# A change to a kernel

A Trainium2 kernel in raw Bass. Each change is traced through the code before it is run; then its result is given, and at the end why.

## The inputs

From the reference program:

~~~python
D_MODEL = 1024
BATCH = 1
SEQ = 512
DEPTH = 1
MIX_WIDTH = D_MODEL
MOBA_WIDTH = MIX_WIDTH // 2
MOBA_HEAD_DIM = 64
MOBA_HEADS = MOBA_WIDTH // MOBA_HEAD_DIM
MOBA_BLOCK = 256
MOBA_TOPK = 3
QUERY_CHUNK = 128
GDN_WIDTH = MIX_WIDTH - MOBA_WIDTH
GDN_HEAD_DIM = 128
GDN_HEADS = GDN_WIDTH // GDN_HEAD_DIM
GDN_CONV = 4
GDN_CHUNK = 64
IN_SPLITS = (MOBA_WIDTH,) * 4 + (GDN_WIDTH,) * 4 + (GDN_HEADS, GDN_HEADS)
IN_WIDTH = sum(IN_SPLITS)
RMS_EPS = 1e-6
NEG_INF = -1e30
A_HEADS = 4
A_DK = 128
A_DV = 128
A_CHUNK = 64
A_QK_W = A_HEADS * A_DK
A_V_W = A_HEADS * A_DV
B_HEADS = 8
B_KV_GROUPS = 2
B_HPG = B_HEADS // B_KV_GROUPS
B_HEAD_DIM = 64
B_Q_W = B_HEADS * B_HEAD_DIM
B_KV_W = B_KV_GROUPS * B_HEAD_DIM
CMP_LEN = 32
CMP_STRIDE = 16
CMP_HIDDEN = 256
SEL_LEN = 64
SEL_TOPK = 16
WINDOW = 512
Q_BLOCK = 128
FORCE_SCORE = 1e4
NEG = -1e30
ROPE_THETA = 500000.0
ROT_DIM = B_HEAD_DIM // 4
D_FF = 4 * D_MODEL
EPS = 1e-6
N_IN = int(sum(IN_SIZES))
def setup_inputs(seed=0):
    out = dict(first_inputs(seed))
    for name, value in second_inputs(seed + 1).items():
        if name != "x":
            out[name + "_2"] = value
    return out
def setup_inputs(seed=0):
    import zlib
    import numpy as np
    out = dict(_drawn_inputs(seed))
    spreads = {}
    factors = {'norm1_g_2': 5.4,
     'lb_param_2': 2.814,
     'hgrn_norm_g_2': 8.0,
     'cmp_pe_k_2': 8.0,
     'cmp_pe_v_2': 38.128,
     'cmp_w1_k_2': 2.87,
     'cmp_w2_k_2': 2.875,
     'norm2_g_2': 14.184,
     'final_g_2': 7.791}
    for name, (base, spread) in spreads.items():
        noise = np.random.default_rng([zlib.crc32(name.encode()), seed]).standard_normal(out[name].shape)
        drawn = base * np.exp(spread * noise) if base else spread * noise
        out[name] = __import__('jax').numpy.asarray(drawn.astype(out[name].dtype))
    for name, factor in factors.items():
        out[name] = (out[name] * factor).astype(out[name].dtype)
    return out
~~~

## The kernel

This version passes the check below. Parts that the changes do not touch are left out, as marked.

~~~python
from contextlib import ExitStack
import numpy as np
import concourse.bass as bass
from concourse import mybir
F32 = mybir.dt.float32
F32R = mybir.dt.float32r
I32 = mybir.dt.int32
ALU = mybir.AluOpType
ACT = mybir.ActivationFunctionType
AX = mybir.AxisListType.X
P = 128
T = 512
NT = T // P
D = 1024
KD = D // P
NC = 512
EPS = 1e-6
BIG = 1e30
H1, DH = 8, 64
HG, DG = 4, 128
N_CMP, CMP_C = 31, 32
N_GATE = 24
FF = 4096
LEVELS = (1, 2, 4, 8, 16, 32, 64)
HG_CHUNK = 64
UPS = 4
# ... lines 27 to 31 left out
GATE_SLABS = 4
BR_UNITS = 8
# ... lines 34 to 36 left out
U_DZ = U_D1 + UPS * D1_SLABS
# ... lines 38 to 40 left out
U_AI = U_B2 + UPS * B2_SLABS
U_Q2 = U_AI + UPS
U_GATE = U_Q2 + UPS * Q2_SLABS
U_BR = U_GATE + UPS * GATE_SLABS
U_O2 = U_BR + BR_UNITS
U_FF = U_O2 + UPS * O2_SLABS
SLAB_D1 = 1
SLAB_DZ = SLAB_D1 + D1_SLABS
# ... lines 49 to 51 left out
SLAB_AI = SLAB_B2 + B2_SLABS
SLAB_Q2 = SLAB_AI + 1
SLAB_GATE = SLAB_Q2 + Q2_SLABS
SLAB_BR = SLAB_GATE + GATE_SLABS
SLAB_O2 = SLAB_BR + 4
SLAB_FF = SLAB_O2 + O2_SLABS
SLABS_HALF = FF1_SLABS + 2
U_HALF = UPS * FF1_SLABS + 2 * FF2_UNITS
N_UNITS = U_FF + FF_HALVES * U_HALF
RING = 4
PARTS = 2
def _columns(parts):
    at, out = 0, {}
    for name, n in parts:
        out[name] = (at, at + n)
        at += n
    return out, at
CONST_COLS, N_CONST = _columns(
    [("ident", P), ("tri", P), ("ones", P), ("future", P), ("rope_swap", P)]
# ... lines 71 to 73 left out
PARAM_COLS, N_PARAM = _columns(
    [("norm_pre", KD), ("norm1", KD), ("norm2", KD), ("conv", 48), ("gdn_norm", 1), ("hgrn_norm", 1),
     ("lb", 8), ("a_log", HG), ("dt_bias", HG)])
def constant_table():
    c = np.zeros((P, N_CONST), np.float32)
    def put(name, value):
        a, b = CONST_COLS[name]
        c[:, a:b] = value
    row, col = np.arange(P)[:, None], np.arange(P)[None, :]
    put("ident", row == col)
    put("tri", row <= col)
    put("ones", 1.0)
    put("future", np.where(col >= row, 0.0, -BIG))
    swap = np.zeros((P, P), np.float32)
    for g in (0, DH):
        for d in range(8):
            swap[g + d + 8, g + d] = -1.0
            swap[g + d, g + d + 8] = 1.0
    put("rope_swap", swap)
    for s in LEVELS:
        put(f"level{s}", (col // (2 * s) == row // (2 * s)) & (col // s % 2 == 1) & (row // s % 2 == 0))
    dist = row + (T - P) - np.arange(T)[None, :]
    put("alibi", np.where(dist >= 0, 0.5 * dist, BIG))
    put("causal", np.where(dist >= 0, 0.0, BIG))
    t = np.arange(NT)[None, :, None] * P + np.arange(P)[:, None, None]
    cc = np.arange(CMP_C)[None, None, :]
    seen = (16 * cc + 31 <= t) & (cc < N_CMP)
    put("cmp_hide", np.where(seen, 0.0, BIG).reshape(P, -1))
    put("cmp_keep", seen.reshape(P, -1))
    inv = (500000.0 ** (-np.arange(0, 16, 2) / 16)).astype(np.float32)
    d = np.arange(P) % DH
    put("inv_freq", np.where(d < 16, inv[d % 8], 0.0)[:, None])
    return c
def slab_units(w):
    k, n = w.shape
    w = np.pad(w, ((0, 0), (0, NC - n))) if n < NC else w
    return w.reshape(k // (2 * P), 2, P, NC).transpose(0, 2, 1, 3).reshape(-1, P, 2 * NC)
def by_partition(v):
    return v.reshape(-1, P).T
def two_blocks(nc, units, consts, params, x, w_ba, norm_post, final_g, positions, pe_kv, w1_kv, w2_kv, out):
    ctx = ExitStack()
    base = (nc.sbuf_base + 31) // 32 * 32
    KB = 1024
    def sb(name, shape, dtype, at):
        return nc.alloc_sbuf_tensor_at(name, shape, dtype, offset=base + int(at * KB))
    with ctx:
        def sem(name):
            return ctx.enter_context(nc.semaphore(name))
        C = sb("consts_sb", [P, N_CONST], F32, 0)
        R = sb("rstd_row", [P, T], F32, 11.5)
        PAR = sb("params_sb", [P, N_PARAM], F32, 14)
        SMALL = sb("small", [P, 384], F32, 14.5)
# ... lines 126 to 128 left out
        X = sb("residual", [P, NT, D], F32, 48)
        ht_hi = sb("ht_hi", [P, KD, T], F32R, 64)
        ht_lo = sb("ht_lo", [P, KD, T], F32R, 80)
        def const(name):
            a, b = CONST_COLS[name]
            return C[:, a:b]
        def param(name, k=0, n=1):
            a = PARAM_COLS[name][0] + k
            return PAR[:, a:a + n]
        ident = const("ident")
        PB = sb("feature_major", [P, 20, T], F32, 96)
        PA = sb("token_major", [P, 3, NT, NC], F32, 136)
# ... lines 141 to 148 left out
        KM = sb("gdn_k_tok", [P, HG, NT, DG], F32, 160)
        VM = sb("gdn_v_tok", [P, HG, NT, DG], F32, 168)
        GO = sb("gdn_out", [P, NT, HG, DG], F32, 112)
        g_names = ("KT", "TG", "IB", "EG", "DEC", "AT", "INT", "QD", "KBG", "KDEC", "VB", "U", "TI", "S")
        G = {n: sb(f"gdn_{n}", [P, HG, DG], F32, 176 + 2 * i) for i, n in enumerate(g_names)}
# ... lines 154 to 156 left out
        kz = sb("k_padded", [P, 4, 2, T], F32, 96)
        q_st1 = sb("q_staged", [P, 2, T], F32, 192)
        pr1 = sb("probs", [P, 4, T], F32, 180)
        pt1 = sb("probs_t", [P, 2, T], F32, 188)
        alibi = [sb("alibi_even", [P, T], F32, 176), sb("alibi_odd", [P, T], F32, 200)]
        mixed = sb("mixed", [P, NT, D], F32, 96)
        post_w = sb("norm_post_sb", [P, D], F32, 196)
        acc = [nc.alloc_psum_tensor(f"acc{b}", [P, NC], F32) for b in range(4)]
        aux = [nc.alloc_psum_tensor(f"aux{b}", [P, NC], F32) for b in range(4)]
# ... lines 166 to 176 left out
        dve = sem("dve_step")
# ... lines 178 to 181 left out
        class Steps:
            def __init__(self, eng, semaphore):
                self.eng, self.sem, self.at, self.made = eng, semaphore, 0, 0
            def __call__(self, instruction):
                self.at = self.at + 1
                self.made += 1
                instruction.then_inc(self.sem, 1)
                self.eng.wait_ge(self.sem, self.at)
            def loop(self, count, per, first=0):
                start = self.at
                with self.eng.Fori(first, first + count) as i:
                    self.at = i * per + (start - first * per)
                    before = self.made
                    yield i
                    assert self.made - before == per, (self.made - before, per)
                self.at = start + count * per
        def alone(eng):
            eng.sem_inc(wait_passed, 1)
        def split_product(pe, bank, first_operand, second_operand, start, stop):
            (ah, al), (bh, bl) = first_operand, second_operand
            nc.tensor.matmul(bank, ah, bh, start=start, stop=False)
            nc.tensor.matmul(bank, ah, bl, start=False, stop=False)
            return nc.tensor.matmul(bank, al, bh, start=False, stop=stop)
        def weight_piece(pe, unit, j, b, k0, hi, lo, slab, first, last, tokens_out):
            slot = j % PARTS
            if b == 0:
                pe.wait_ge(w_split, unit + 1)
            if first:
                pe.wait_ge(acc_out[b], slab)
            for kk in range(2):
                k = k0 + kk
                cols = slice(b * P, (b + 1) * P)
                if tokens_out:
                    w = (w_hi[:, slot, kk], w_lo[:, slot, kk])
                    a = (hi[:, k, cols], lo[:, k, cols])
                    done = split_product(pe, acc[b][:], a, w, first and kk == 0, last and kk == 1)
                else:
                    w = (w_hi[:, slot, kk, cols], w_lo[:, slot, kk, cols])
                    a = (hi[:, k], lo[:, k])
                    done = split_product(pe, acc[b][:], w, a, first and kk == 0, last and kk == 1)
            if b == 3:
                done.then_inc(unit_used, 1)
            elif last:
                done.then_inc(acc_ready[b], 1)
        def weight_slab(pe, unit, hi, lo, slab, tokens_out, units=UPS, operand=None):
            for j in range(units):
                if operand is not None:
                    pe.wait_ge(operand[0], operand[1] + (2 * j + 2))
                for b in range(4):
                    weight_piece(pe, unit + j, j, b, 2 * j, hi, lo, slab, j == 0, j == units - 1, tokens_out)
        def slab_in_pieces(pe, unit, hi, lo, slab, tokens_out, units=UPS):
            at = [0]
            def fill(n):
                for p in range(at[0], min(at[0] + n, 4 * units)):
                    j, b = divmod(p, 4)
                    weight_piece(pe, unit + j, j, b, 2 * j, hi, lo, slab, j == 0, j == units - 1, tokens_out)
                at[0] += n
            return fill
        def wait_bank(eng, b, slab, last_unit):
            if b < 3:
                eng.wait_ge(acc_ready[b], slab + 1)
            else:
                eng.wait_ge(unit_used, last_unit + 1)
        def flip_chunk(pe, source, k, n):
            if n >= 4:
                pe.wait_ge(flip_lo, n - 3)
                pe.wait_ge(flip_hi, n - 3)
            for t in range(NT):
                done = nc.tensor.transpose(aux[k % 4][:, t * P:(t + 1) * P], source(t, k), ident)
            done.then_inc(flipped, 1)
        def flip_on_tensor(pe, source, chunks, count):
            for k in range(chunks):
                flip_chunk(pe, source, k, count + k)
        def residual_chunk(t, k):
            return X[:, t, k * P:(k + 1) * P]
        def weight_unit(pe, unit, j, hi, lo, slab, tokens_out, count):
            pe.wait_ge(flip_lo, count + 2 * j + 2)
            for b in range(4):
                weight_piece(pe, unit + j, j, b, 2 * j, hi, lo, slab, j == 0, j == UPS - 1, tokens_out)
# ... lines 261 to 274 left out
        def flip_hi_part(act, hi, chunks, count, weight):
            for k in range(chunks):
                act.wait_ge(flipped, count + k + 1)
                nc.scalar.activation(hi[:, k], aux[k % 4][:], ACT.Copy, scale=weight(k)).then_inc(flip_hi, 1)
        def flip_lo_chunk(eng, hi, lo, k, count, weight):
            eng.wait_ge(flip_hi, count + k + 1)
            nc.vector.scalar_tensor_tensor(out=lo[:, k], in0=aux[k % 4][:], scalar=weight(k),
                                           in1=hi[:, k].bitcast(F32), op0=ALU.mult,
                                           op1=ALU.subtract).then_inc(flip_lo, 1)
        def flip_lo_part(eng, hi, lo, chunks, count, weight):
            for k in range(chunks):
                flip_lo_chunk(eng, hi, lo, k, count, weight)
        FLIP1, FLIP_MIXED = 0, KD
        FLIP2 = FLIP_MIXED + KD
        FLIP_A, FLIP_B = FLIP2 + KD, FLIP2 + KD + 4
        FLIP3 = FLIP_B + 4
        def rsqrt(step, v, y, t):
            step(nc.vector.tensor_scalar(y.bitcast(I32), v.bitcast(I32), -0.5, float(0x5f3759df),
                                         ALU.mult, ALU.add))
            for _ in range(3):
                step(nc.vector.scalar_tensor_tensor(out=t, in0=y, scalar=-0.5, in1=y,
                                                    op0=ALU.mult, op1=ALU.mult))
                step(nc.vector.tensor_tensor(t, t, v, ALU.mult))
                step(nc.vector.scalar_tensor_tensor(out=y, in0=t, scalar=1.5, in1=y,
                                                    op0=ALU.add, op1=ALU.mult))
        def rstd_row(eng, step, rows):
            for t in range(NT):
                done = nc.vector.tensor_scalar(diag[:, t * P:(t + 1) * P], ident, rstd[:, t:t + 1], None, ALU.mult)
                if t < NT - 1:
                    step(done)
            done.then_inc(diag_ready, 1)
            eng.wait_ge(row_summed, rows + 1)
            nc.vector.tensor_copy(R[:], aux[0][:]).then_inc(row_ready, 1)
            eng.wait_ge(row_ready, rows + 1)
        def small(a, n):
            return SMALL[:, a:a + n]
        ff_scale = small(348, 4)
        ss, rstd, tmp4 = small(0, 4), small(4, 4), small(8, 4)
        beta, gcol, ba, rkq, ssq = small(16, 16), small(32, 16), small(48, 32), small(80, 32), small(112, 32)
        eg, egl, dl, c_bk = small(144, 16), small(160, 16), small(176, 16), small(192, 16)
        c_kbg, c_kdec, c_rq = small(208, 16), small(224, 16), small(240, 16)
        half_ss = small(340, 8)
        go_ss, go_rs, t32, nega = small(272, 16), small(288, 16), small(304, 32), small(336, 4)
        nmin, psum_, rs8 = small(0, 16), small(48, 16), small(80, 16)
        q_staged = sem("q_staged")
        scored = sem("scored")
        biased = sem("biased")
        probs = sem("probs_ready")
        probs_flipped = sem("probs_flipped")
        probs_out = sem("probs_out")
        weighed = sem("weighed")
        values_used = sem("values_used")
        STEPS = H1 * NT
        MOBA, SELECTED, WINDOW = 0, STEPS, 2 * STEPS
        class Banks:
            def __init__(self, scores, flips, values, q_st, pr, pt):
                self.scores, self.flips, self.values = scores, flips, values
                self.q_st, self.pr, self.pt, self.ring = q_st, pr, pt, len(scores)
                self.lag = max(1, self.ring - 2)
        def attention_on_tensor(pe, first, steps, B, keys, values, fill):
            def scores(n):
                if n >= steps:
                    return
                t = n % NT
                if n % 8 == 0:
                    pe.wait_ge(q_staged, first // 8 + n // 8 + 1)
                if n >= B.ring:
                    pe.wait_ge(biased, first + n - B.ring + 1)
                w = (t + 1) * P
                nc.tensor.matmul(B.scores[n % B.ring][:, :w], B.q_st[:, n // 8 % 2, t * P:(t + 1) * P],
                                 keys(n)[:, :w], start=True, stop=True).then_inc(scored, 1)
            def flip(n):
                pe.wait_ge(probs, first + n + 1)
                if n >= len(B.flips):
                    pe.wait_ge(probs_out, first + n - len(B.flips) + 1)
                for j in range(n % NT + 1):
                    done = nc.tensor.transpose(B.flips[n % len(B.flips)][:, j * P:(j + 1) * P],
                                               B.pr[:, n % B.ring, j * P:(j + 1) * P], ident)
                done.then_inc(probs_flipped, 1)
            def weigh(n):
                t = n % NT
                pe.wait_ge(probs_out, first + n + 1)
                back = min(n, len(B.values) - 1)
                pe.wait_ge(values_used, first + n - back + 1)
                for j in range(t + 1):
                    done = nc.tensor.matmul(B.values[n % len(B.values)][:, :DH],
                                            B.pt[:, n % 2, j * P:(j + 1) * P],
                                            values(n, j), start=j == 0, stop=j == t)
                done.then_inc(weighed, 1)
            for n in range(B.ring - 1):
                scores(n)
            for n in range(steps):
                scores(n + B.ring - 1)
                fill(n)
                flip(n)
                if n:
                    weigh(n - 1)
            weigh(steps - 1)
        def attention_on_scalar(act, first, steps, B, beside):
            def move(n):
                w = (n % NT + 1) * P
                act.wait_ge(probs_flipped, first + n + 1)
                nc.scalar.activation(B.pt[:, n % 2, :w], B.flips[n % len(B.flips)][:, :w],
                                     ACT.Copy).then_inc(probs_out, 1)
            for n in range(steps + B.lag):
                if n < steps:
                    w, m = (n % NT + 1) * P, n % 16
                    act.wait_ge(biased, first + n + 1)
                    if n >= 16:
                        act.wait_ge(values_used, first + n - 16 + 2)
                    nc.scalar.activation(B.pr[:, n % B.ring, :w], B.pr[:, n % B.ring, :w], ACT.Exp,
                                         scale=-1.0, bias=nmin[:, m:m + 1],
                                         accum_out=psum_[:, m:m + 1]).then_inc(probs, 1)
                if n >= B.lag:
                    move(n - B.lag)
                beside(n)
        def attention_on_vector(eng, first, steps, B, step, stage, bias, gate, result, beside):
            def staged(pair):
                stage(pair, B.q_st[:, pair % 2]).then_inc(q_staged, 1)
            def negate(n):
                w, m = (n % NT + 1) * P, n % 16
                eng.wait_ge(scored, first + n + 2)
                if n >= B.ring:
                    eng.wait_ge(probs_flipped, first + n - B.ring + 1)
                alone(eng)
                nc.vector.tensor_tensor_reduce(
                    out=B.pr[:, n % B.ring, :w], in0=B.scores[n % B.ring][:, :w], in1=bias(n)[:, T - w:],
                    scale=1.0, scalar=3.0e38, op0=ALU.add, op1=ALU.min,
                    accum_out=nmin[:, m:m + 1]).then_inc(biased, 1)
            def finish(n):
                m = n % 16
                eng.wait_ge(weighed, first + n + 1)
                step(nc.vector.reciprocal(rs8[:, m:m + 1], psum_[:, m:m + 1]))
                op = ALU.mult
                if gate is not None:
                    op = ALU.add
                    step(nc.vector.tensor_tensor(rs8[:, m:m + 1], rs8[:, m:m + 1], gate(n), ALU.mult))
                nc.vector.scalar_tensor_tensor(out=result(n), in0=B.values[n % len(B.values)][:, :DH],
                                               scalar=rs8[:, m:m + 1], in1=result(n),
                                               op0=ALU.mult, op1=op).then_inc(values_used, 1)
            staged(0)
            staged(1)
            for n in range(steps + B.ring):
                if n < steps:
                    negate(n)
                    if n % 8 == 2 and 8 < n < steps - 8:
                        staged(n // 8 + 1)
                if n >= B.ring:
                    finish(n - B.ring)
                beside(n)
        post_in = sem("post_in")
        names = ("x_squares normalized ba_split ba_product ba_row_out ba_flipped ba_tanh ba_in ba_exps "
                 "sp_log conv_done conv_silu k_padded g_flip g_copy g_square g_reduced gate_sums "
                 "gate_cols gate_exps gate_done tg_ready row_sums qk_ready e_ready dec_in dec_ready u0 "
                 "t0 t0_out masked merged x_ready x_out tx_ready solved wt_ready wn_out vn_ready vn_out "
                 "o_ready o_out o_square z_silu mixed_squares post_done go_done ").split()
        on = {n: sem(n) for n in names}
        def as_heads(bank):
            return bank[:].rearrange("p (h t) -> p h t", h=HG)
        def tile_of(buf, first, n):
            return buf[:, first:first + HG, bass.ts(n, P)]
        def heads(column):
            return column.rearrange("p (t h) -> p t h", h=HG)
        def spread(column, n):
            return column.unsqueeze(2).to_broadcast([P, HG, n])
        def each_head(table):
            return table.unsqueeze(1).to_broadcast([P, HG, table.shape[1]])
        moba_banks = Banks([aux[0], aux[1], acc[0], acc[1]], [aux[2], acc[2]], [aux[3], acc[3]], q_st1, pr1, pt1)
        PB2 = sb("feature_major_2", [P, 16, T], F32, 96)
        PA2 = sb("token_major_2", [P, 3, NT, NC], F32, 128)
        VH, AG, VSW = PA2[:, 0], PA2[:, 1], PA2[:, 2]
        YB = sb("y_b", [P, NT, NC], F32, 152)
        OA = sb("hgrn_out", [P, NT, HG, DG], F32, 152)
        hn = ("B", "E", "KD0", "KD1", "KT0", "KT1", "QL0", "QL1", "KL0", "KL1", "KTM", "AM", "SS", "SQ")
        HB = {n: sb(f"hgrn_{n}", [P, T], F32, 160 + 2 * i) for i, n in enumerate(hn)}
        LF = sb("hgrn_log_f", [P, HG, T], F32, 144)
        restart = sb("hgrn_restart", [P, T], F32, 188)
        rope = sb("rope_tables", [P, 2, T], F32, 190)
        rope_t = sb("rope_temp", [P, 2, T], F32, 194)
        pos = sb("positions_sb", [P, T], I32, 202)
        kz2 = sb("k_padded_2", [P, 2, 2, T], F32, 160)
        kc2 = sb("cmp_tokens", [P, 2, 2, T], F32, 198)
        xc = sb("cmp_blocks", [P, 2, 2, 8, 2, CMP_C], F32, 176)
        w1 = sb("cmp_w1", [P, 2, 8, 256], F32, 96)
        w2 = sb("cmp_w2", [P, 2, 2, P], F32, 128)
        hid4 = sb("cmp_hidden_4", [P, 2, 2, 4, CMP_C], F32, 130)
        hid = sb("cmp_hidden", [P, 2, 2, 2, CMP_C], F32, 132)
        pe = sb("cmp_positions", [P, 2, 16], F32, 133)
        kcz = sb("cmp_keys", [P, 2, CMP_C], F32, 133.25)
        sg = sb("branch_gates", [P, NT, N_GATE], F32, 133.5)
        vcz = sb("cmp_values", [P, 2, 4, DH], F32, 134)
        lc = sb("cmp_logits", [P, NT, 8, CMP_C], F32, 184)
        pc = sb("cmp_probs", [P, NT, 8, CMP_C], F32, 188)
        pct = sb("cmp_probs_t", [P, NT, 2, P], F32, 192)
        q_st2 = sb("q_staged_2", [P, 2, T], F32, 168)
        pr2 = sb("probs_2", [P, 2, T], F32, 172)
        pt2 = sb("probs_t_2", [P, 2, T], F32, 176)
        branch_banks = Banks([aux[0], aux[1]], [aux[2]], [aux[3]], q_st2, pr2, pt2)
        gate_a = sb("gate_tanh_a", [P, 8, T], F32, 96)
        gate_b = sb("gate_tanh_b", [P, 8, T], F32, 180)
        ya_hi, ya_lo = sb("ya_hi", [P, 4, T], F32R, 120), sb("ya_lo", [P, 4, T], F32R, 196)
        yb_hi, yb_lo = sb("yb_hi", [P, 4, T], F32R, 112), sb("yb_lo", [P, 4, T], F32R, 160)
        mt_hi, mt_lo = sb("mt_hi", [P, KD, T], F32R, 128), sb("mt_lo", [P, KD, T], F32R, 144)
        TM = sb("merged_b", [P, 2, T], F32, 168)
        ff_hi, ff_lo = sb("ff_hi", [P, 16, T], F32R, 96), sb("ff_lo", [P, 16, T], F32R, 128)
        ff_r, ff_s = sb("ff_relu", [P, 4, T], F32, 176), sb("ff_square", [P, 4, T], F32, 184)
        fin_w = sb("final_sb", [P, D], F32, 192)
        c1, c2, h_ss, h_rs = small(16, 4), small(20, 4), small(32, 16), small(48, 16)
        neg_c1, decs = small(28, 4), (small(24, 4), small(12, 4))
        mn16, sm16 = small(64, 16), small(80, 16)
        names2 = ("x2_squares normalized2 lb_in lb_tanh lb_done h_am gate_th h_th h_f h_lf h_b h_exps h_tail h_et "
                 "h_kl h_ktflip h_ktm h_attn h_kv h_states h_o h_oa h_summed rot_ready rot_used roped "
                 "cmp_moved cmp_blocks hid_out hid4_ready cmp_kv cmp_z c_scores c_shift c_exp c_probs "
                 "c_flip c_flip_out c_values c_out sine m_merged mt_hi_s mt_lo_s x3_squares "
                 "normalized3 square_s ffhi_s fflo_s x4_squares final_s trig_in gate_tanh v_scaled g_silu ya_ready hid_zero ").split()
        for n in names2:
            on[n] = sem(n)
        pos_in, fin_in, pe_in, w2_in = sem("pos_in"), sem("fin_in"), sem("pe_in"), sem("w2_in")
        w1_in = [sem(f"w1_in{j}") for j in range(2)]
        w1_used = sem("w1_used")
        CHUNKS = HG_CHUNK
        def chunked(buf):
            return buf[:].rearrange("p (t c s) -> p t c s", c=2, s=CHUNKS)
        ROPED = (12, 13, 14, 8, 9, 10, 11)
        N_ROPED = len(ROPED)
        def rotate(pe, bank, ch):
            nc.tensor.matmul(bank[:], const("rope_swap"), PB2[:, ch], start=True, stop=True)\
                .then_inc(on["rot_ready"], 1)
        def hgrn_head_on_tensor(pe, h, fill):
            KD, KT, QL, KL = (HB[f"{n}{h % 2}"] for n in ("KD", "KT", "QL", "KL"))
            fill(4)
            if h == 3:
                pe.wait_ge(on["rot_used"], 4)
            if h:
                pe.wait_ge(on["h_ktm"], h)
            pe.wait_ge(on["h_kl"], h + 1)
            for t in range(NT):
                done = nc.tensor.transpose(aux[0][:, t * P:(t + 1) * P], KL[:, t * P:(t + 1) * P], ident)
            done.then_inc(on["h_ktflip"], 1)
            if h:
                pe.wait_ge(on["h_am"], h)
            for t in range(NT):
                a, m, z = t * P, t * P + CHUNKS, (t + 1) * P
# ... lines 518 to 546 left out
        def pe_second(pe):
# ... lines 548 to 560 left out
            for kv in range(2):
# ... lines 562 to 564 left out
                for ab in range(2):
                    pe.wait_ge(w1_in[ab], 16 * (kv + 1))
                    for hh in range(2):
                        for lp in range(8):
                            bank = aux[2 * (1 - kv) + hh]
                            o = bank[:, 0:2 * CMP_C].rearrange("p (g c) -> p g c", g=2)[:, :, 0:N_CMP]
                            done = nc.tensor.matmul(o, w1[:, ab, lp, hh * P:(hh + 1) * P],
                                                    xc[:, kv, ab, lp, :, ab:ab + N_CMP],
# ... lines 573 to 588 left out
            for g in range(2):
                for hh in range(2):
                    done = nc.tensor.matmul(aux[3][:, g * DH:(g + 1) * DH], hid4[:, hh, g], w2[:, 1, hh, 0:DH],
                                            start=hh == 0, stop=hh == 1)
            done.then_inc(on["cmp_kv"], 1)
# ... lines 594 to 620 left out
            def branch_fill(n):
                if n < 48:
                    gates[n // 16](1)
                else:
                    halves[(n - 48) // 8](1)
            def branch_values(n, j):
                a = n // STEPS * P + n // NT % 2 * DH
                return VSW[:, j, a:a + DH]
            attention_on_tensor(pe, SELECTED, 2 * STEPS, branch_banks, lambda n: kz2[:, n // STEPS, n // NT % 2],
                                branch_values, branch_fill)
            pe.wait_ge(values_used, WINDOW + STEPS + 1)
# ... lines 632 to 662 left out
        def hgrn_exps_on_scalar(act, h):
            act.wait_ge(on["h_b"], h + 1)
            if h:
                act.wait_ge(on["h_kl"], h)
            nc.scalar.activation(HB["E"][:], HB["B"][:], ACT.Exp).then_inc(on["h_exps"], 1)
            if h >= 2:
                act.wait_ge(on["h_attn"], h - 1)
            nc.scalar.activation(HB[f"KD{h % 2}"][:], HB["B"][:], ACT.Exp, scale=-1.0).then_inc(on["h_exps"], 1)
            act.wait_ge(on["h_tail"], h + 1)
            kt = HB[f"KT{h % 2}"]
            nc.scalar.activation(kt[:], kt[:], ACT.Exp).then_inc(on["h_et"], 1)
        def hgrn_head_on_scalar(act, h):
            act.wait_ge(on["h_ktflip"], h + 1)
            nc.scalar.activation(HB["KTM"][:], aux[0][:], ACT.Copy).then_inc(on["h_ktm"], 1)
            act.wait_ge(on["h_o"], h + 1)
            nc.scalar.activation(OA[:, :, h], aux[3][:].rearrange("p (t d) -> p t d", t=NT),
                                 ACT.Copy).then_inc(on["h_oa"], 1)
            if h:
                act.wait_ge(on["h_summed"], h + 1)
            nc.scalar.activation(HB["SQ"][:], aux[3][:], ACT.Square).then_inc(on["h_oa"], 1)
        def act_second(act):
# ... lines 684 to 700 left out
            for b in range(4):
                wait_bank(act, b, SLAB_AI, U_AI + UPS - 1)
                nc.scalar.activation(VH[:, b], acc[b][:], ACT.Copy, scale=rstd[:, b:b + 1]).then_inc(acc_out[b], 1)
            act.wait_ge(on["trig_in"], 1)
            nc.scalar.activation(rope[:], rope[:], ACT.Sin).then_inc(on["sine"], 1)
            def move_tokens(kv, ch):
                for g in range(2):
                    src = PB2[g * DH:(g + 1) * DH, ch]
                    act.dma_start(kc2[0:DH, kv, g], src).then_inc(on["cmp_moved"], 16)
                    act.dma_start(kc2[DH:P, kv, g, 0:T - 1], src[:, 1:T]).then_inc(on["cmp_moved"], 16)
            for h in range(HG):
                hgrn_head_on_scalar(act, h)
                if h + 2 < HG:
                    hgrn_exps_on_scalar(act, h + 2)
                for b in range(4):
                    wait_bank(act, b, h + SLAB_Q2, h * UPS + (U_Q2 + UPS - 1))
                    if h >= 2:
                        nc.scalar.activation(PA2[:, h - 1, b], acc[b][:], ACT.Copy,
                                             scale=rstd[:, b:b + 1]).then_inc(acc_out[b], 1)
                    else:
                        nc.scalar.activation(PB2[:, h * 4 + (8 + b)], acc[b][:], ACT.Copy).then_inc(acc_out[b], 1)
                if h == 2:
                    act.wait_ge(on["roped"], 1)
# ... lines 724 to 761 left out
            for t in range(NT):
                act.wait_ge(on["c_values"], t + 1)
                nc.scalar.activation(YB[:, t], aux[t % 2][:], ACT.Copy).then_inc(on["c_out"], 1)
            def gates_tanh(n, gate, at):
                for b in range(4):
                    act.wait_ge(acc_out[b], SLAB_GATE + n + 1)
                nc.scalar.activation(gate[:, at:at + 4], gate[:, at:at + 4], ACT.Tanh,
                                     scale=0.5).then_inc(on["gate_tanh"], 1)
            gates_tanh(0, gate_a, 0)
            def gates_beside(n):
                if n % 16 == 4 and n // 16 in (1, 2, 3):
                    gates_tanh(n // 16, *((gate_a, 4), (gate_b, 0), (gate_b, 4))[n // 16 - 1])
            attention_on_scalar(act, SELECTED, 2 * STEPS, branch_banks, gates_beside)
            flip_hi_part(act, yb_hi, 4, FLIP_B, lambda k: 1.0)
            with act.Fori(0, 2) as s:
# ... lines 777 to 785 left out
            with act.Fori(0, FF_HALVES) as f:
                with act.Fori(0, FF1_SLABS) as i:
                    for b in range(4):
                        act.wait_ge(on["fflo_s"], f * 16 + i * 4 + 1)
                        wait_bank(act, b, f * SLABS_HALF + i + SLAB_FF, f * U_HALF + i * UPS + (U_FF + UPS - 1))
                        nc.scalar.activation(ff_r[:, b], acc[b][:], ACT.Relu).then_inc(acc_out[b], 1)
                    for b in range(4):
                        act.wait_ge(on["square_s"], f * 16 + i * 4 + (b + 1))
# ... lines 794 to 799 left out
        TWO_PI_PARTS = (6.28125, 2029.0 / 2 ** 20, 2 * np.pi - 6.28125 - 2029.0 / 2 ** 20)
        ROUND = 1.5 * 2 ** 23
        def dve_second(eng, step):
            V = nc.vector
            def mean_root(squares):
                eng.wait_ge(squares, NT)
                step(V.tensor_scalar(ss, ss, 1.0 / D, EPS, ALU.mult, ALU.add))
                rsqrt(step, ss, rstd, tmp4)
            def rotary_tables():
                eng.wait_ge(pos_in, 16)
                ang, turns = rope_t[:, 0], rope_t[:, 1]
                step(V.tensor_copy(turns, pos[:]))
                step(V.tensor_scalar(ang, turns, const("inv_freq"), None, ALU.mult))
                for s, quarter in ((0, 0.25), (1, 0.0)):
                    red = rope[:, s]
# ... lines 815 to 821 left out
                    if s == 0:
                        step(V.tensor_scalar(red, red, float(np.pi / 2), None, ALU.add))
                    done = V.tensor_scalar(red, red, 3.1415925, -3.1415925, ALU.min, ALU.max)
                    if s == 0:
# ... lines 826 to 831 left out
            def feature_slab_out(i):
                for b in range(4):
                    wait_bank(eng, b, i + SLAB_B2, i * UPS + (U_B2 + UPS - 1))
                    V.tensor_tensor(PB2[:, i * 4 + b], acc[b][:], R[:], ALU.mult).then_inc(acc_out[b], 1)
            feature_slab_out(0)
            V.tensor_tensor(c1, param("lb", 0, 4), param("lb", 4, 4), ALU.subtract).then_inc(on["lb_in"], 1)
# ... lines 838 to 840 left out
            step(V.tensor_scalar(c1, c1, -0.5, 0.5, ALU.mult, ALU.add))
            V.tensor_scalar(neg_c1, c1, -1.0, None, ALU.mult).then_inc(on["lb_done"], 1)
            rotary_tables()
            feature_slab_out(1)
# ... lines 845 to 849 left out
            eng.wait_ge(on["lb_done"], 1)
            def rotary(bank, n):
                ch, turned = ROPED[n], rope_t[:, n % 2]
                eng.wait_ge(on["rot_ready"], n + 1)
                V.tensor_tensor(turned, bank[:], rope[:, 1], ALU.mult).then_inc(on["rot_used"], 1)
                step(V.tensor_tensor(PB2[:, ch], PB2[:, ch], rope[:, 0], ALU.mult))
                eng.wait_ge(on["rot_used"], n + 2)
                V.tensor_tensor(PB2[:, ch], PB2[:, ch], turned, ALU.add).then_inc(on["roped"], 1)
                eng.wait_ge(on["roped"], n + 1)
            def hgrn_gates_on_vector(h):
                B, E, KD, KT, QL, KL = HB["B"], HB["E"], *(HB[f"{n}{h % 2}"] for n in ("KD", "KT", "QL", "KL"))
# ... lines 861 to 939 left out
            for s in range(2):
                for g in range(2):
                    rows = slice(g * DH, (g + 1) * DH)
                    step(V.tensor_copy(kz2[rows, s, g], PB2[rows, 13 + s]))
            eng.wait_ge(pe_in, 16)
# ... lines 945 to 970 left out
            for g in range(2):
                rows = slice(g * DH, (g + 1) * DH)
                step(V.tensor_copy(kcz[rows, g], aux[2][rows, g * CMP_C:(g + 1) * CMP_C]))
            for h in range(4):
                rows = slice(h * CMP_C, (h + 1) * CMP_C)
                done = V.tensor_copy(vcz[rows, :, h], aux[3][rows, 0:2 * DH].rearrange("p (g d) -> p g d", g=2))
                if h < 3:
                    step(done)
            done.then_inc(on["cmp_z"], 1)
            def tables_of(name, a):
                table = const(name)[:, 2 * a * CMP_C:2 * (a + 1) * CMP_C].rearrange("p (t c) -> p t c", t=2)
                return table.unsqueeze(2).to_broadcast([P, 2, 8, CMP_C])
            def per_row(column):
                return column.rearrange("p (t h) -> p t h", t=2)
            def each_column(column):
                return per_row(column).unsqueeze(3).to_broadcast([P, 2, 8, CMP_C])
            for a in range(2):
                half = slice(2 * a, 2 * a + 2)
                eng.wait_ge(on["c_scores"], a + 1)
                for t in range(2):
                    step(V.scalar_tensor_tensor(
                        out=lc[:, 2 * a + t], in0=aux[a][:].rearrange("p (t h c) -> p t h c", t=2, h=8)[:, t],
                        scalar=-DH ** -0.5, in1=tables_of("cmp_hide", a)[:, t], op0=ALU.mult, op1=ALU.add))
                step(V.tensor_reduce(per_row(mn16), lc[:, half], AX, ALU.min))
                V.tensor_tensor(lc[:, half], each_column(mn16), lc[:, half], ALU.subtract)\
                    .then_inc(on["c_shift"], 1)
            for a in range(2):
# ... lines 998 to 1000 left out
                step(V.tensor_reduce(per_row(sm16), pc[:, half], AX, ALU.add))
                step(V.tensor_scalar(sm16, sm16, 1e-30, None, ALU.max))
                step(V.reciprocal(sm16, sm16))
                step(V.tensor_tensor(per_row(sm16), per_row(sm16),
                                     sg[:, half].rearrange("p t (h b) -> p t h b", b=3)[:, :, :, 0], ALU.mult))
                V.tensor_tensor(pc[:, half], pc[:, half], each_column(sm16), ALU.mult).then_inc(on["c_probs"], 1)
            def scale_gate(n, b, gate, at):
                wait_bank(eng, b, SLAB_GATE + n, U_GATE + UPS * n + UPS - 1)
                V.tensor_tensor(gate[:, at + b], acc[b][:], R[:], ALU.mult).then_inc(acc_out[b], 1)
            for b in range(4):
                scale_gate(0, b, gate_a, 0)
            eng.wait_ge(on["c_out"], NT)
            def branch_a_out(s, b):
                if s == 0 and b == 0:
                    eng.wait_ge(on["gate_tanh"], 2)
                chunk = gate_a[:, s * 4 + b]
                wait_bank(eng, b, SLAB_BR + s, U_BR + 2 * s + 1)
                V.scalar_tensor_tensor(out=chunk, in0=chunk, scalar=1.0, in1=acc[b][:], op0=ALU.add,
                                       op1=ALU.mult).then_inc(acc_out[b], 1)
            def banks_beside(n):
                slab, b = divmod(n - 14, 16)
                if 0 <= slab < 3 and b < 4:
                    scale_gate(slab + 1, b, *((gate_a, 4), (gate_b, 0), (gate_b, 4))[slab])
                half, b = divmod(n - 54, 8)
                if 0 <= half < 2 and b < 4:
                    branch_a_out(half, b)
            def branch_head(n):
                return n // NT % 2 * 4 + n // 8 % 4
            def branch_gate(n):
                a = branch_head(n) * 3 + 1 + n // STEPS
                return sg[:, n % NT, a:a + 1]
            def branch_result(n):
                a = branch_head(n) * DH
                return YB[:, n % NT, a:a + DH]
            eng.wait_ge(values_used, SELECTED + 1)
            attention_on_vector(eng, SELECTED, 2 * STEPS, branch_banks, step,
                                lambda pair, out: V.tensor_scalar(out, PB2[:, 8 + pair % 4], -DH ** -0.5, None, ALU.mult),
                                lambda n: const("causal"), branch_gate, branch_result, banks_beside)
            eng.wait_ge(on["gate_tanh"], 4)
            flip_lo_part(eng, yb_hi, yb_lo, 4, FLIP_B, lambda k: 1.0)
            def merged_lo(s, b):
                eng.wait_ge(on["mt_hi_s"], s * 4 + (b + 1))
                V.scalar_tensor_tensor(out=mt_lo[:, s * 4 + b], in0=gate_b[:, s * 4 + b], scalar=0.5,
                                       in1=mt_hi[:, s * 4 + b].bitcast(F32), op0=ALU.mult,
                                       op1=ALU.subtract).then_inc(on["mt_lo_s"], 1)
            with eng.Fori(0, 2) as s:
                for b in range(4):
                    both = gate_b[:, s * 4 + b]
                    wait_bank(eng, b, s + (SLAB_BR + 2), s * 2 + (U_BR + 5))
                    V.scalar_tensor_tensor(out=TM[:, b % 2], in0=both, scalar=1.0, in1=acc[b][:], op0=ALU.add,
                                           op1=ALU.mult).then_inc(acc_out[b], 1)
                    eng.wait_ge(acc_out[b], s + (SLAB_BR + 3))
# ... lines 1053 to 1055 left out
                merged_lo(s, 3)
            def add_to_residual(slab, last_unit, n, scale=None):
                for b in range(4):
                    wait_bank(eng, b, slab, last_unit)
                    cols = X[:, b, n * NC:(n + 1) * NC] if isinstance(n, int) else X[:, b, bass.ts(n, NC)]
                    if scale is None:
                        V.tensor_tensor(cols, cols, acc[b][:], ALU.add).then_inc(acc_out[b], 1)
                    else:
                        V.scalar_tensor_tensor(out=cols, in0=acc[b][:], scalar=scale[:, b:b + 1], in1=cols,
                                               op0=ALU.mult, op1=ALU.add).then_inc(acc_out[b], 1)
            for i in range(O2_SLABS):
# ... lines 1067 to 1090 left out
        def sp_rest(sp):
            rows = out.rearrange("(t p) d -> p t d", p=P)
            for t in range(NT):
                sp.wait_ge(on["final_s"], t + 1)
                sp.dma_start(rows[:, t], xn[:, t]).then_inc(stored, 16)
            sp.wait_ge(stored, 16 * NT)
# ... lines 1097 to 1100 left out
            def columns_in(q):
                cols = slice(q * 2 * P, (q + 1) * 2 * P)
                sp.dma_start(X[:, :, cols], rows[:, :, cols]).then_inc(x_in[q], 16)
            def unit_in(j):
                sp.dma_start(raw[:, j].rearrange("p k n -> p (k n)"), units[j]).then_inc(raw_in[j], 16)
# ... lines 1106 to 1123 left out
            def split(unit, i, j, reused):
                pool.wait_ge(raw_in[j], i * 16 + 16)
                if reused:
                    pool.wait_ge(unit_used, unit - (PARTS - 1))
                    alone(pool)
                slot = j % PARTS
                nc.gpsimd.tensor_copy(w_hi[:, slot], raw[:, j]).then_inc(hi_split, 1)
                pool.wait_ge(hi_split, unit + 1)
                nc.gpsimd.tensor_tensor(w_lo[:, slot], raw[:, j], w_hi[:, slot].bitcast(F32),
                                        ALU.subtract).then_inc(w_split, 1)
# ... lines 1134 to 1138 left out
        def delta_tile_on_tensor(pe, n, fill):
            def per_head(bank, left, right, start=True, stop=True):
                for h in range(HG):
                    done = nc.tensor.matmul(bank[:, h * P:(h + 1) * P], left(h), right(h), start=start, stop=stop)
                return done
            pe.wait_ge(on["tg_ready"], n + 1)
            nc.tensor.matmul(aux[0][:], const("ones"), G["TG"][:], start=True, stop=True)
# ... lines 1146 to 1190 left out
        def _(pe):
# ... lines 1192 to 1194 left out
            def chunk_ready(k):
                pe.wait_ge(x_in[k // 2], 16)
                if k == KD - 1:
                    pe.wait_ge(consts_in, 16)
# ... lines 1199 to 1233 left out
            for b in range(4):
                pe.wait_ge(acc_out[b], SLAB_O1)
            attention_on_tensor(pe, MOBA, STEPS, moba_banks, lambda n: kz[:, n // 8, n // NT % 2],
                                lambda n, j: V1[:, j, n // NT * DH:(n // NT + 1) * DH], lambda n: None)
            pe.wait_ge(on["go_done"], NT)
            pe.wait_ge(values_used, MOBA + STEPS + 1)
# ... lines 1240 to 1258 left out
        def _(act):
# ... lines 1260 to 1293 left out
            for b in range(4):
                wait_bank(act, b, SLAB_DZ, U_DZ + UPS - 1)
                nc.scalar.activation(DZ[:, b], acc[b][:], ACT.Silu, scale=rstd[:, b:b + 1]).then_inc(acc_out[b], 1)
            act.wait_ge(on["gate_cols"], 1)
            nc.scalar.activation(eg, aux[2][:, 0:16], ACT.Exp).then_inc(on["gate_exps"], 1)
# ... lines 1299 to 1301 left out
            for by_token in (False, True):
                with act.Fori(2 * by_token, 2 * by_token + 2) as n:
                    delta_tile_on_scalar(act, n)
                    for b in range(4):
                        wait_bank(act, b, n + SLAB_Q1, n * UPS + (U_Q1 + UPS - 1))
                        if by_token:
                            nc.scalar.activation(PA[:, n + -2, b], acc[b][:], ACT.Copy,
                                                 scale=rstd[:, b:b + 1]).then_inc(acc_out[b], 1)
                        else:
                            nc.scalar.activation(PB[:, n * 4 + (12 + b)], acc[b][:], ACT.Copy).then_inc(acc_out[b], 1)
                    act.wait_ge(on["o_out"], n + 2)
                    nc.scalar.activation(G["AT"][:], GO[:, n], ACT.Square).then_inc(on["o_square"], 1)
# ... lines 1314 to 1317 left out
            act.dma_start(post_w[:], norm_post).then_inc(post_in, 16)
            attention_on_scalar(act, MOBA, STEPS, moba_banks, lambda n: None)
            flip_hi_part(act, ht_hi, KD, FLIP_MIXED, lambda k: param("gdn_norm") if k >= 4 else 1.0)
            for n in range(O1_SLABS):
                for b in range(4):
                    wait_bank(act, b, n + SLAB_O1, n * UPS + (U_O1 + UPS - 1))
                    nc.scalar.activation(xn[:, b, n * NC:(n + 1) * NC], acc[b][:], ACT.Square,
                                         accum_out=half_ss[:, 4 * n + b:4 * n + b + 1])\
                        .then_inc(on["mixed_squares"], 1)
            act_second(act)
        @block.vector
        def _(eng):
            step = Steps(eng, dve)
# ... lines 1331 to 1333 left out
            V = nc.vector
            def row_norm(squares, n, width):
                step(V.tensor_scalar(ss, ss, 1.0 / width, EPS, ALU.mult, ALU.add))
                rsqrt(step, ss, rstd, tmp4)
# ... lines 1338 to 1351 left out
            for i in step.loop(3, 12):
                for b in range(4):
                    wait_bank(eng, b, i + SLAB_D1, i * UPS + (U_D1 + UPS - 1))
                    V.tensor_tensor(PB[:, i * 4 + b], acc[b][:], R[:], ALU.mult).then_inc(acc_out[b], 1)
                for b in range(4):
                    eng.wait_ge(acc_out[b], i + (SLAB_D1 + 1))
# ... lines 1358 to 1360 left out
                    taps = PAR[:, bass.ds(i * 16 + (PARAM_COLS["conv"][0] + 4 * b), 4)]
                    step(V.tensor_scalar(conv4[:, b], src, taps[:, 3:4], None, ALU.mult))
                    for back in (1, 2):
                        step(V.scalar_tensor_tensor(out=conv4[:, b, back:], in0=src[:, :T - back],
# ... lines 1365 to 1385 left out
            def prepare_tile(n):
                four = bass.ts(n, HG)
                step(V.tensor_tensor(G["TG"][:], each_head(const("tri")), spread(gcol[:, four], P), ALU.mult))
                step(V.tensor_copy(G["KT"][:], tile_of(PB, 4, n)))
                V.tensor_tensor(G["IB"][:], each_head(ident), spread(c_bk[:, four], P),
                                ALU.mult).then_inc(on["tg_ready"], 1)
# ... lines 1392 to 1395 left out
            eng.wait_ge(on["g_reduced"], 9)
            step(V.tensor_scalar(ssq, ssq, EPS, None, ALU.add))
            rsqrt(step, ssq, rkq, t32)
            rq, rk = rkq[:, 0:16], rkq[:, 16:32]
# ... lines 1400 to 1402 left out
            prepare_tile(0)
            step(V.tensor_scalar(c_rq, rq, DG ** -0.5, None, ALU.mult))
            eng.wait_ge(on["gate_exps"], 2)
            step(V.tensor_tensor(c_kbg, c_bk, eg, ALU.mult))
# ... lines 1407 to 1426 left out
                def mask_level(m):
                    V.tensor_tensor(G[f"MA{(m + 1) % 2}"][:], G["AT"][:], each_head(const(f"level{LEVELS[m + 1]}")),
                                    ALU.mult).then_inc(on["masked"], 1)
# ... lines 1430 to 1453 left out
                    step(V.tensor_tensor(G["S"][:], G["S"][:], spread(egl[:, four], DG), ALU.mult))
                    step(V.tensor_tensor(G["S"][:], G["S"][:], as_heads(aux[3]), ALU.add))
# ... lines 1456 to 1459 left out
            def pad_keys(m):
                if m < 4:
                    step(V.memset(kz[:, m], 0.0))
                    for h in range(2):
                        rows = slice(h * DH, (h + 1) * DH)
                        step(V.tensor_tensor(kz[rows, m, h], PB[rows, 16 + m], R[rows], ALU.mult))
            for n in step.loop(NT - 1, 15):
                delta_tile_on_vector(n, lambda m: None, lambda n: prepare_tile(n + 1), False)
            for b in range(4):
                eng.wait_ge(acc_out[b], SLAB_Q1 + 2)
            def make_alibi(n):
                step(V.tensor_copy(alibi[0][:], const("alibi")))
                V.tensor_scalar(alibi[1][:], const("alibi"), 0.5, None, ALU.mult).then_inc(on["k_padded"], 1)
            delta_tile_on_vector(NT - 1, pad_keys, make_alibi, True)
            step(V.tensor_scalar(go_ss, go_ss, 1.0 / DG, EPS, ALU.mult, ALU.add))
# ... lines 1475 to 1517 left out
def kernel(**inputs):
# ... lines 1519 to 1524 left out
    gate = w2[:, 3352:5400]
# ... lines 1526 to 1540 left out
    def put(name, value):
        p, q = PARAM_COLS[name]
        params[:, p:q] = value
# ... lines 1544 to 1570 left out
    aps = {k: nc.dram_tensor(k, v.shape, mybir.dt.from_np(v.dtype), kind="ExternalInput").ap()
           for k, v in arrays.items()}
    result = nc.dram_tensor("result", (T, D), F32, kind="ExternalOutput").ap()
# ... lines 1574 to 1577 left out
~~~

## The check

Each version is built for the chip and then run in the instruction-level simulator with its race detector on. The run must end, and the outputs must be finite and agree with the reference within bounds. A version can fail by a data race, a semaphore race, a deadlock, NaN or inf, wrong values, a read of memory that it has not written, or a refusal by the build. The simulator fills memory that was never written with NaN and refuses most reads of bytes that still belong to an earlier tile.

## Change 1, to the kernel above

~~~diff
--- before.py
+++ after.py
@@ -357,7 +357,7 @@
                 back = min(n, len(B.values) - 1)
                 pe.wait_ge(values_used, first + n - back + 1)
                 for j in range(t + 1):
-                    done = nc.tensor.matmul(B.values[n % len(B.values)][:, :DH],
+                    done = nc.tensor.matmul(B.values[n % len(B.values)],
                                             B.pt[:, n % 2, j * P:(j + 1) * P],
                                             values(n, j), start=j == 0, stop=j == t)
                 done.then_inc(weighed, 1)
@@ -409,7 +409,7 @@
                 if gate is not None:
                     op = ALU.add
                     step(nc.vector.tensor_tensor(rs8[:, m:m + 1], rs8[:, m:m + 1], gate(n), ALU.mult))
-                nc.vector.scalar_tensor_tensor(out=result(n), in0=B.values[n % len(B.values)][:, :DH],
+                nc.vector.scalar_tensor_tensor(out=result(n), in0=B.values[n % len(B.values)],
                                                scalar=rs8[:, m:m + 1], in1=result(n),
                                                op0=ALU.mult, op1=op).then_inc(values_used, 1)
             staged(0)
@@ -439,7 +439,9 @@
             return column.unsqueeze(2).to_broadcast([P, HG, n])
         def each_head(table):
             return table.unsqueeze(1).to_broadcast([P, HG, table.shape[1]])
-        moba_banks = Banks([aux[0], aux[1], acc[0], acc[1]], [aux[2], acc[2]], [aux[3], acc[3]], q_st1, pr1, pt1)
+        def value_slots(*banks):
+            return [bank[:, k * DH:(k + 1) * DH] for k in range(4) for bank in banks]
+        moba_banks = Banks([aux[0], aux[1], acc[0], acc[1]], [aux[2], acc[2]], value_slots(aux[3], acc[3]), q_st1, pr1, pt1)
         PB2 = sb("feature_major_2", [P, 16, T], F32, 96)
         PA2 = sb("token_major_2", [P, 3, NT, NC], F32, 128)
         VH, AG, VSW = PA2[:, 0], PA2[:, 1], PA2[:, 2]
@@ -469,7 +471,7 @@
         q_st2 = sb("q_staged_2", [P, 2, T], F32, 168)
         pr2 = sb("probs_2", [P, 2, T], F32, 172)
         pt2 = sb("probs_t_2", [P, 2, T], F32, 176)
-        branch_banks = Banks([aux[0], aux[1]], [aux[2]], [aux[3]], q_st2, pr2, pt2)
+        branch_banks = Banks([aux[0], aux[1]], [aux[2]], value_slots(aux[3]), q_st2, pr2, pt2)
         gate_a = sb("gate_tanh_a", [P, 8, T], F32, 96)
         gate_b = sb("gate_tanh_b", [P, 8, T], F32, 180)
         ya_hi, ya_lo = sb("ya_hi", [P, 4, T], F32R, 120), sb("ya_lo", [P, 4, T], F32R, 196)
~~~

### Trace

1. The diff, hunk by hunk.
- `weigh`: the matmul output becomes `B.values[n % len(B.values)]` with no `[:, :DH]`. It touches PSUM aux[3]/acc[3]; `back` still depends on `len(B.values)`.
- `finish`: `in0` becomes the same list entry.
- `value_slots` is new: for k in 0..3, for each bank, it makes columns k*64..k*64+63. MOBA has 8 entries over aux[3] and acc[3].
- `branch_banks`: 4 entries, all in aux[3].

2. Shapes and legality. Each entry is a [128, 64] fp32 slice, 256 bytes wide, with k=3 ending at column 256 of 512. The old output was also [128, 64] fp32. `bank` is the PSUM tensor, so slicing gives an access pattern. `finish` has one PSUM tensor input, and `result(n)` and the scalar are in SBUF. `DH` is defined before the helper. Legal.

3. Does a second group's `start=True` damage an older slot? At branch n=1, PE writes aux[3][:, 64:128] with start on j=0. Per the Trainium skill's page on PSUM, this clears the bank's written bits but not its data. Group n=0 is already complete in PE order, and groups never interleave. Slot 0 keeps its values.

4. Slot reuse. `pe.wait_ge(values_used, first + n - back + 1)`. The line `eng.wait_ge(values_used, SELECTED + 1)` after 32 MOBA steps shows one extra count, so finish(k) brings the value to first+k+2.
- MOBA: n=0 waits first+0+1; n=7 has back 7 and waits first+1; n=8 waits first+2, which is finish(0); n=31 waits first+25, which is finish(23). Slot n%8 is free.
- Branch, back=min(n,3): n=4 waits first+2, finish(0); n=30 waits first+28, finish(26); n=63 waits first+61, finish(59). Slot n%4 is free.
The bytes of one slot are protected.

5. Is the bank protected as well? Formerly branch had one entry and back=0: weigh(n) waited first+n+1, which is finish(n-1), the last reader of aux[3]. MOBA had back=1: weigh(n) waited finish(n-2), the last reader of that bank. Now branch weigh(5) waits only finish(1), while finish(4) reads aux[3][:, 0:64] and weigh(5) writes aux[3][:, 64:128]. Both cover all four quadrants.

6. Could another wait order finish(4) before weigh(5)? Branch has ring 2, lag 1.
- PE before weigh(5) (iteration n=6): scores(7) waits `biased` first+6, negate(5). flip(6) waits `probs` first+7, exp(6), hence `biased` first+7, negate(6); it also waits `probs_out` first+6, move(5). weigh(5) waits `probs_out` first+6.
- DVE trip n=6: `negate(n)` is negate(6), then `finish(n - B.ring)` is finish(4). It follows negate(6) in the queue, so the negate(6) count says nothing about it.
- ACT: exp waits `values_used` only for n>=16, by first+n-14, a distance far too old. move waits only `probs_flipped`.
- `fill` waits on `acc_out` in weight_piece at first pieces; the `scale_gate` increments come in banks_beside at n=14..17 and so on, not on every trip. Fill bodies in pe_second are partly left out, but one call per trip issues one piece.
Nothing printed orders finish(4) before weigh(5). The reverse order does not exist either, since finish(4) waits only `weighed` first+5, weigh(4).

7. MOBA, ring 4, lag 2. weigh(10) writes aux[3] and waits finish(2). It needs move(10), issued in ACT trip 12 after exp(12), hence negate(12). finish(8), reading aux[3] slot 0, is issued in DVE trip 12 after negate(12). finish(8) is therefore also unordered with weigh(10). This already applies to weigh(2): it needs negate(4), while finish(0) follows negate(4) and reads aux[3][:, 0:64]; weigh(2) writes aux[3][:, 64:128] after waiting only for first+1. The earliest exposure is weigh(2).

8. Does disjointness of columns help? The Trainium skill's PSUM page says a TensorE write and a VectorE read in one bank and quadrant at once raise a collision, even at disjoint columns, and that guarding must be by bank. It does not help.

9. Remaining hazards. `B.pt[n % 2]`: move(n) waits `probs_flipped` for flip(n), which PE issues after weigh(n-2); matmuls complete in order, so it stays safe. `B.pr` is guarded by `probs_flipped`, and the 16 `psum_` columns by the n>=16 wait. Dropping waits adds no cycle. After the attention, PE waits `values_used` for the full count, so later use of the bank is ordered.

10. Weighing. Values and reuse hold, with no deadlock or build problem found. The fault is the lost bank-level wait: weigh(2) against finish(0) in MOBA, then weigh(n) against finish(n-1) throughout the branch. Actual overlap depends on timing, especially in MOBA, but no semaphore orders the pairs. The forecast is a PSUM bank conflict reported by the race detector; the residual doubt is whether disjoint columns are flagged when timing keeps them apart.

Verdict before the run: it fails with a data race (chance of passing: 17 in 100).

### Result

The version failed with a data race.

~~~text
PsumBankConflict: PSUM bank conflict (core 0): PE WRITE(aux3) and the earlier DVE READ(aux3) both use PSUM bank 7, partitions 0-31, and nothing orders them: the earlier instruction is DVE instruction #303 and engine PE is only synchronized with DVE instructions through #301.
Prior Instruction I-7388 : DVE TensorScalarPtr wait:S[dve_step]>=158 out=[dt.float32@token_major_60_set+2048:[[6144, 128], [1, 64]]] in=[dt.float32@aux3_set:[[512, 128], [1, 64]], dt.float32@small_52_set+80:[[384, 128], [1, 1]], dt.float32@token_major_60_set+2048:[[6144, 128], [1, 64]]] op0=AluOpType.mult reverse0=False op1=AluOpType.mult reverse1=False apply_transpose=False is_tensor_scalar_addr=False is_scalar_tensor_tensor=True is_tensor_tensor_scan=False negate_second_output=False  update:S[values_used]++1
Current Instruction I-1464 :  PE Matmult wait:S[values_used]>=1 out=[dt.float32@aux3_set+64:[[512, 128], [1, 64]]] in=[dt.float32@token_major_60_set:[[6144, 128], [1, 64]], dt.float32@probs_t_90_set:[[1024, 128], [1, 128]]] start_tensor_calc=True stop_tensor_calc=False tile_size=(128, 128) tile_position=(0, 0) 
~~~

## Why change 1 failed

Another version passed the same check. Against the failing version (the hunks that bear on the fault; 2 others are left out):

~~~diff
--- before.py
+++ after.py
@@ -439,9 +440,7 @@
             return column.unsqueeze(2).to_broadcast([P, HG, n])
         def each_head(table):
             return table.unsqueeze(1).to_broadcast([P, HG, table.shape[1]])
-        def value_slots(*banks):
-            return [bank[:, k * DH:(k + 1) * DH] for k in range(4) for bank in banks]
-        moba_banks = Banks([aux[0], aux[1], acc[0], acc[1]], [aux[2], acc[2]], value_slots(aux[3], acc[3]), q_st1, pr1, pt1)
+        moba_banks = Banks([aux[0], aux[1], acc[0], acc[1]], [aux[2], acc[2]], [aux[3], acc[3]], q_st1, pr1, pt1)
         PB2 = sb("feature_major_2", [P, 16, T], F32, 96)
         PA2 = sb("token_major_2", [P, 3, NT, NC], F32, 128)
         VH, AG, VSW = PA2[:, 0], PA2[:, 1], PA2[:, 2]
@@ -471,7 +470,7 @@
         q_st2 = sb("q_staged_2", [P, 2, T], F32, 168)
         pr2 = sb("probs_2", [P, 2, T], F32, 172)
         pt2 = sb("probs_t_2", [P, 2, T], F32, 176)
-        branch_banks = Banks([aux[0], aux[1]], [aux[2]], value_slots(aux[3]), q_st2, pr2, pt2)
+        branch_banks = Banks([aux[0], aux[1]], [aux[2]], [aux[3]], q_st2, pr2, pt2)
         gate_a = sb("gate_tanh_a", [P, 8, T], F32, 96)
         gate_b = sb("gate_tanh_b", [P, 8, T], F32, 180)
         ya_hi, ya_lo = sb("ya_hi", [P, 4, T], F32R, 120), sb("ya_lo", [P, 4, T], F32R, 196)
~~~

The message pairs PE `weigh(2)` with DVE `finish(0)` in MOBA. `value_slots(aux[3], acc[3])` makes entries 0 and 2 both lie in aux[3], at columns 0-63 and 64-127, which matches the write at `aux3_set+64` and the read at `aux3_set`.

The list now has 8 entries, so `back = min(n, len(B.values) - 1)` is 2 for n=2. The wait becomes `values_used` >= 0+2-2+1 = 1, as printed, and `finish(0)` only brings it to 2. `weigh(2)` also needs move(2), which ACT issues after exp(4), hence `negate(4)`. DVE issues the reciprocal and the reading instruction of `finish(0)` after that. `negate(4)` is likely #301, with the read at #303.

The change treats slot ownership as enough. The deciding rule, stated by both the message and the Trainium skill's PSUM page, is that different engines must be ordered by bank and quadrant, even at disjoint columns.

Restoring `[aux[3], acc[3]]` gives back=1 and a wait for 2, which is `finish(0)`. Restoring `[aux[3]]` gives back=0, so `weigh(n)` waits for `finish(n-1)`. Both cure the ordering. The passing kernel had the same protection. On a chip, an overlap would raise a collision and can corrupt the read; whether these two overlap in time is not run.

The trace in hindsight. The forecast was right. Step 7 decided it: `weigh(2)` waits for `values_used` 1 and is known to follow only `negate(4)`, while `finish(0)` comes later in the DVE queue. The message shows that pair, with that wait value. Step 8 supplied the bank rule. 

The result settles the doubt in step 10: the checker flags disjoint columns of one bank when no semaphore orders the accesses. The branch pairs in steps 5 and 6 were not reached (not run). The passing version lacks them, because its one-entry list makes `weigh(n)` wait for `finish(n-1)`. Step 6 rested partly on left-out bodies of the fill in `pe_second`. Step 4 inferred the extra `values_used` count, and the printed wait value agrees.

When a PSUM bank is cut into column slots to deepen a ring and reuse waits are computed from the slot count, check that a TensorE write to one slot is still ordered, one way or the other, with the VectorE read of every other slot in that bank and quadrant.
